# A change to a kernel

A Trainium2 kernel in raw Bass. Each change is traced through the code before it is run; then its result is given, and at the end why.

## The inputs

From the reference program:

~~~python
D_MODEL = 1024
BATCH = 1
SEQ = 512
DEPTH = 1
CHUNK = 64
RET_HEADS = 4
RET_QK_DIM = 256
RET_V_DIM = 256
RET_QK = RET_HEADS * RET_QK_DIM
RET_V = RET_HEADS * RET_V_DIM
POOL_WINDOWS = (2, 4, 8, 16)
POOL_GROUPS = 4
POOL_GROUP_DIM = 256
POOL_WIDTH = POOL_GROUPS * POOL_GROUP_DIM
N_BRANCH = 2
IN_WIDTH = 2 * RET_QK + 2 * RET_V + POOL_WIDTH + N_BRANCH * D_MODEL
D_FF = 2816
ROPE_BASE = 10000.0
NORM_EPS = 1e-6
FFN_RES_WEIGHT = 0.5
D_MIX = D_MODEL
D_CONV = D_MIX // 2
CONV_GROUPS = 8
CONV_GROUP_DIM = D_CONV // CONV_GROUPS
CONV_WIDTH = 3
GDN_HEADS = 4
GDN_HEAD_DIM = (D_MIX - D_CONV) // GDN_HEADS
GDN_WIDTH = GDN_HEADS * GDN_HEAD_DIM
GDN_CONV_WIDTH = 4
GDN_CHUNK = 64
D_IN_PROJ = 3 * D_CONV + 4 * GDN_WIDTH + 2 * GDN_HEADS
_drawn_inputs = setup_inputs
def setup_inputs(seed=0):
    out = dict(first_inputs(seed))
    for name, value in second_inputs(seed + 1).items():
        if name != "x":
            out[name + "_2"] = value
    return out
def setup_inputs(seed=0):
    import zlib
    import numpy as np
    out = dict(_drawn_inputs(seed))
    spreads = {}
    factors = {'norm_ffn1': 3.792,
     'norm_mix': 2.679,
     'gate_bias': 8.0,
     'pool_scale': 4.948,
     'norm_ffn2': 5.662,
     'gdn_dt_bias_2': 64.0,
     'gdn_out_norm_2': 3.844,
     'ffn2_norm_2': 3.477,
     'gdn_A_log_2': 8.0}
    for name, (base, spread) in spreads.items():
        noise = np.random.default_rng([zlib.crc32(name.encode()), seed]).standard_normal(out[name].shape)
        drawn = base * np.exp(spread * noise) if base else spread * noise
        out[name] = __import__('jax').numpy.asarray(drawn.astype(out[name].dtype))
    for name, factor in factors.items():
        out[name] = (out[name] * factor).astype(out[name].dtype)
    return out
~~~

## The kernel

This version passes the check below. Parts that the changes do not touch are left out, as marked.

~~~python
from contextlib import ExitStack
import numpy as np
import concourse.bass as bass
from concourse import mybir
F32 = mybir.dt.float32
F32R = mybir.dt.float32r
ALU = mybir.AluOpType
ACT = mybir.ActivationFunctionType
P = 128
S = 512
D = 1024
KD = D // P
FF = 2816
KF = FF // P
EPS = 1e-6
NT = S // P
HEADS = 4
DK = 256
W2 = 128
POOL = (2, 4, 8, 16)
PADP = 16
HI_SLOTS = 4
LIMIT = 212512
# ... lines 24 to 30 stand in the diff
          ("ffn2_in0", 42 - 3 * NPLAIN[2]), ("ffn2_out0", 12), ("ffn2_in1", 35), ("ffn2_out1", 10), ("gdn", 28), ("mo_conv", 4),
          ("mix2_out", 4), ("ffn3_in0", 42 - 3 * NPLAIN[3]), ("ffn3_out0", 12), ("ffn3_in1", 35), ("ffn3_out1", 10)]
FIRST, NB = {}, 0
for _name, _count in PHASES:
# ... lines 35 to 37 left out
for _name, _count in PHASES:
    OUT0[_name] = _n
    _n += 4 * NPLAIN[int(_name[3])] * _name.endswith("0") if "_in" in _name and _name.startswith("ffn") else 8 if "_out" in _name else {"pool_mix": 8, "mo_conv": 8}.get(_name, _count)
PRODUCTS = ("p1", "p6", "p2", "p7", "p5", "p4", "p3")
P1, P6, P2, P7, P5, P4, P3 = range(7)
T2, U3, U4, U1 = range(4)
HALVES = (6, 5)
FACTOR = {"w_ab": 1, "g": 2, "e_q": 3, "keys": 4}
NDOUBLE = 4 * sum(HALVES)
def doubles(f, p):
    first, n, found = sum(HALVES) * f + (HALVES[0] if p else 0), FIRST[f"ffn{f}_in{p}"], []
    for i in range(HALVES[p]):
        plain = p == 0 and i < NPLAIN[f]
# ... lines 51 to 57 left out
HID_COUNT = {d: sum(1 if plain else 2 for e, n0, plain in ALL[:d + 1]) for d in UNIT0}
OUT_SEQ, OUT_END = [], []
for _p in range(2):
    _nk = 2 * HALVES[_p]
# ... lines 62 to 73 left out
RAW, LO, LOADS, LOADED, FREED = {}, {}, [], {}, {}
# ... lines 75 to 84 left out
    after, _free[slot] = _free[slot], NB
# ... lines 86 to 167 left out
RING = {job: int(bank) for job, bank in zip([job for job in PE_ORDER if job[0] in BANKED and job not in
                                             [("ab", (part,)) for part in range(1, 4)]], BANKS)}
VEC = {}
NV = 0
# ... lines 172 to 187 left out
TAIL_PE = {("done", 0): 1, ("sum", 0): 2, ("done", 1): 3, ("spread", 0): 4, ("spread2", 0): 5,
           ("sum", 1): 6, ("spread", 1): 7, ("spread2", 1): 8}
# ... lines 190 to 196 left out
def build(nc, weights, x_t, vectors, const0, const1, const2, out):
    with ExitStack() as ctx:
        top = [0]
        def sbuf_at(name, offset, shape, dt=F32):
            with ExitStack() as c:
                if offset:
                    c.enter_context(nc.sbuf_tensor(name + "_below", [P, offset // 4], F32))
                t = c.enter_context(nc.sbuf_tensor(name, [P] + list(shape), dt))
            size = 4 * int(np.prod(shape))
            top[0] = max(top[0], offset + size)
            return t, offset + (size + 31) // 32 * 32
        def sem(name):
            return ctx.enter_context(nc.semaphore(name))
        at = 0
        h, at = sbuf_at("h", at, [KD, S])
        x_hi, at = sbuf_at("x_hi", at, [KD, S], F32R)
        x_lo, at = sbuf_at("x_lo", at, [KD, S], F32R)
        wide = 4 * TILES * P
        w_at = [at + i * wide for i in range(4)]
        at += 4 * wide
        w_hi, at = sbuf_at("w_hi", at, [HI_SLOTS, TILES * P], F32R)
        square_r, _ = sbuf_at("square_r", at, [2, S], F32R)
        square, at = sbuf_at("square", at, [2, S])
        sumsq, at = sbuf_at("sumsq", at, [S])
        root, at = sbuf_at("root", at, [8])
        inv, at = sbuf_at("inv", at, [8])
        rstd, at = sbuf_at("rstd", at, [S])
        vec, at = sbuf_at("vec", at, [NV])
        cst, at = sbuf_at("cst", at, [NC0])
# ... lines 226 to 231 stand in the diff
        hid_lo, a = sbuf_at("hid_lo", a, [2 * HALVES[0], S], F32R)
        f_tmp, _ = sbuf_at("f_tmp", a, [2, S])
        f_up, a = sbuf_at("f_up", a, [2, S])
        f_gate, a = sbuf_at("f_gate", a, [2, S])
        sumsq2, a = sbuf_at("sumsq2", a, [S])
        r_one, a = sbuf_at("r_one", a, [S])
        square2_r, _ = sbuf_at("square2_r", a, [2, S], F32R)
        square2, a = sbuf_at("square2", a, [2, S])
        xm_hi, a = sbuf_at("xm_hi", a, [KD // 2, 4, S // 2], F32R)
        xm_f, _ = sbuf_at("xm_f", a, [KD // 2, 4, S // 2])
        xm_lo, a = sbuf_at("xm_lo", a, [KD // 2, 4, S // 2], F32R)
# ... lines 243 to 258 left out
        v_tok, a = sbuf_at("v_tok", a, [NT, D])
# ... lines 260 to 304 left out
        sums = ctx.enter_context(nc.psum_tensor("sums", [P, S], F32))
        mixbs = ctx.enter_context(nc.psum_tensor("mixbs", [P, 3, S], F32))
        acc = [accs[:, i, :] for i in range(4)]
        mixb = [mixbs[:, i, :] for i in range(3)]
        r_a, r_b, r_c = accs[:, 0:2, 0:S // 2], accs[:, 2:4, 0:S // 2], mixbs[:, 0:2, 0:S // 2]
        t1, t2 = slice(0, S // 2), slice(S // 2, S)
        ones, ident = cst[:, C_ONES:C_ONES + P], cst[:, C_IDENT:C_IDENT + P]
# ... lines 312 to 317 stand in the diff
            i = 16 * SMALL.index(name)
            return small[:, i:i + 16]
        def per_head(name, c):
            i = 16 * SMALL.index(name) + 4 * c
            return small[:, i:i + 4].unsqueeze(2).to_broadcast([P, HEADS, P])
        def halves(t, odd, lane):
            return t[:, odd::2, 2 * lane * P:2 * (lane + 1) * P]
# ... lines 325 to 338 left out
        b22_done = sem("b22_done")
        xm_hi_done = sem("xm_hi_done")
# ... lines 341 to 346 left out
        h_added = sem("h_added")
# ... lines 348 to 356 left out
        sq_done = sem("sq_done")
        sq_summed = sem("sq_summed")
        x_hi_done = sem("x_hi_done")
        x_done = sem("x_done")
        summed = sem("summed")
        rooted = sem("rooted")
        normed = sem("normed")
        spread = sem("spread")
# ... lines 365 to 371 stand in the diff
        h_final = sem("h_final")
        zeroed = sem("zeroed")
        dve_step = sem("dve_step")
# ... lines 375 to 473 left out
        def counter(engine, semaphore):
            count = [0]
            def step(instruction):
                count[0] += 1
                instruction.then_inc(semaphore, 1)
                engine.wait_ge(semaphore, count[0])
            return step
        SUM = {}
        for name in (["norm0", "norm1"] + [f"ret{i}" for i in range(HEADS)] + ["norm2", "norm3", "norm3b",
# ... lines 483 to 489 stand in the diff
        for name in (["norm0", "norm1"] + [f"ret{i}" for i in range(HEADS)] + ["norm2", "norm3", "norm3b", "norm4",
                     "norm5"]):
            SPLIT[name] = len(SPLIT)
        GAIN = ["norm_ffn1", "norm_mix", "norm_ffn2", "ffn1_norm_2", "mix_norm_2", "ffn2_norm_2", None]
        FFN_NORM = [0, 2, 3, 5]
# ... lines 495 to 499 left out
        def hid_of(d):
            first = 2 * (d % sum(HALVES) - (HALVES[0] if d % sum(HALVES) >= HALVES[0] else 0))
# ... lines 502 to 504 left out
        def _(sp):
            def load(i):
                slot, after = LOADS[i]
                if after >= 0:
                    sp.wait_ge(block_done, after + 1)
# ... lines 510 to 530 left out
        def _(pe):
# ... lines 532 to 553 left out
            def norm_sum(name, sources, wait, value):
                pe.wait_ge(wait, value)
                if SUM[name]:
                    pe.wait_ge(rooted, SUM[name])
# ... lines 558 to 563 left out
                last.then_inc(summed, 1)
            def split_sum(name, pair=None):
# ... lines 566 to 569 left out
                if SUM[name]:
                    pe.wait_ge(rooted, SUM[name])
# ... lines 572 to 576 left out
                pe.matmul(sums[:, :], ones_r[:, :], pair[:, 0, :], start=False, stop=True).then_inc(summed, 1)
# ... lines 578 to 582 left out
            def operands(i, k):
                even, odd = 2 * k, 2 * k + 1
# ... lines 585 to 592 left out
            def quadrants(f, d, n0, drain):
                for i in range(7):
# ... lines 595 to 618 left out
                    for u in range(2):
                        for k in range(KD // 2):
                            if i == P6 and u == 0 and d % sum(HALVES) == NPLAIN[f]:
# ... lines 622 to 626 left out
            def plain_first(f, n, a):
                r = FFN_NORM[f]
                for k in range(KD):
# ... lines 630 to 633 left out
                        take_block(n)
                        take_bank(a)
                    last = product(n, k, acc[0], x_hi[:, k, :], x_lo[:, k, :], k == 0, k == KD - 1)
                last.then_inc(block_done, 1)
# ... lines 638 to 643 stand in the diff
            def out_tiles(f, p):
                first, out0, ds = FIRST[f"ffn{f}_out{p}"], OUT0[f"ffn{f}_out{p}"], [x[0] for x in doubles(f, p)]
                for g, (m, k) in enumerate(OUT_SEQ[p]):
                    if f == 3 and p == 1 and m == KD - 1:
# ... lines 648 to 662 left out
                    last = product(n, g % 8, acc[m % 4], hid_hi[:, k, :], hid_lo[:, k, :], k == 0, k == 2 * HALVES[p] - 1)
# ... lines 664 to 667 left out
            def ffn(f):
                for p in range(2):
                    drain = OUT0[f"ffn{f}_in{p}"]
                    for i, (d, n0, plain) in enumerate(doubles(f, p)):
                        if plain and i == 0:
                            plain_first(f, n0, drain)
                        elif plain:
                            for b in range(4):
                                dense(n0 + b, drain + b, x_hi, x_lo)
# ... lines 677 to 680 left out
            def last_sum(t):
                if t == 0:
                    pe.wait_ge(rooted, SUM["norm5"] + 1)
# ... lines 684 to 729 left out
            def take(job, semaphore, value):
                at = RING[job]
                if at in emptied:
                    pe.wait_ge(*emptied[at])
                elif at < 2:
                    pe.wait_ge(drained, OUT0["gdn"])
                emptied[at] = (semaphore, value)
# ... lines 737 to 1045 left out
        def _(act):
            def split(n):
                if n >= NB:
                    return
                if n >= HI_SLOTS:
                    act.wait_ge(block_done, n - HI_SLOTS + 1)
                if n in DOUBLE_AT:
                    d, i = DOUBLE_AT[n]
                    if i in (P1, P2, P4):
                        slot, count = LOADED[d, {P1: "a11", P2: "a12", P4: "a22"}[i]]
                        act.wait_ge(loaded[slot], 16 * count)
                    else:
                        act.wait_ge(w_summed, 4 * SEVEN[d] + {P7: 1, P6: 2, P3: 3, P5: 4}[i])
                else:
                    slot, count = LOADED[n]
                    act.wait_ge(loaded[slot], 16 * count)
                act.activation(w_hi[:, n % HI_SLOTS, :], w_raw[RAW[n]][:, :], ACT.Copy).then_inc(hi_split, 1)
            def square_of(r, m):
                i = KD * r + m
                if i >= 2:
# ... lines 1066 to 1090 stand in the diff
                m = KD - 1
                act.wait_ge(sq_summed, 7 * KD - 2)
                halves = [slice(t * S // 2, (t + 1) * S // 2) for t in range(2)]
                def square_half(t):
                    act.wait_ge(tail_dve, TAIL_DVE["h", t])
                    act.activation(square[:, 1, halves[t]], h[:, m, halves[t]], ACT.Square).then_inc(tail_act, 1)
                    act.activation(h[:, m, halves[t]], h[:, m, halves[t]], ACT.Copy,
                                   scale=vcol("final_norm_2", m)).then_inc(y_scaled, 1)
                def root_half(t):
                    act.wait_ge(tail_pe, TAIL_PE["sum", t])
                    act.activation(root[:, 2 * t:2 * t + 2], sums[:, 2 * t:2 * t + 2], ACT.Sqrt, scale=1.0 / D,
                                   bias=eps).then_inc(tail_act, 1)
                def copy_half(t):
                    act.wait_ge(tail_pe, TAIL_PE["spread2", t])
                    act.activation(rstd[:, halves[t]], mixb[2][:, 0:S // 2], ACT.Copy).then_inc(tail_act, 1)
# ... lines 1106 to 1111 left out
            def round_sum(name, whole, semaphore, value, pair=None):
                pair = square_r if pair is None else pair
                act.wait_ge(semaphore, value)
                act.activation(pair[:, 1, :], whole, ACT.Copy).then_inc(sum_hi, 1)
            def round_norm(r):
                round_sum(f"norm{r}", sumsq[:, :], sq_summed, KD * (r + 1))
            def round_ret(hd):
                round_sum(f"ret{hd}", square[:, 0, :], ret_normed, 3 * hd + 1)
            def take_root(name, scale, out):
                act.wait_ge(summed, SUM[name] + 1)
                act.activation(out, sums[:, 0:out.shape[-1]], ACT.Sqrt, scale=scale, bias=eps).then_inc(rooted, 1)
            def silu_plain(d, u):
# ... lines 1124 to 1159 stand in the diff
                split(n0 + 5)
            def ffn(f):
                after = [1, 3, 4, 6][f]
                for p in range(2):
                    for i, (d, n0, plain) in enumerate(doubles(f, p)):
# ... lines 1165 to 1168 left out
                        if i == (0 if p else NPLAIN[f]):
# ... lines 1170 to 1173 left out
                        act.activation(f_s[:, :, :], r_a, ACT.Copy).then_inc(f_acted, 1)
# ... lines 1175 to 1186 left out
                    for u in range(2 * HALVES[p]):
# ... lines 1188 to 1191 left out
                        if p:
                            for m in range(KD):
                                if OUT_END[p][m] // 8 == u:
                                    if after == 6 and m == KD - 1:
# ... lines 1196 to 1198 left out
            def round_hidden(d):
                if d in SEVEN:
                    act.wait_ge(hid_done, HID_COUNT[d] - 1)
                else:
                    act.wait_ge(drained, OUT0[f"ffn{d // sum(HALVES)}_in0"] + 4 * (d % sum(HALVES)) + 4)
                act.activation(hid_hi[:, hid_of(d), :], hid_f[:, hid_of(d), :], ACT.Copy).then_inc(hid_hi_done, 1)
            def gated_mix(phase, sig0):
                first, out0 = FIRST[phase], OUT0[phase]
                branch = 0 if phase == "ret_up" else 1
                for j, (kind, m) in enumerate(GATED):
                    split(first + j + LEAD)
                    if kind == "gate":
# ... lines 1211 to 1214 left out
                        act.activation(m_sig[:, m % 2, :], m_tmp[:, m % 2, :], ACT.Sigmoid,
                                       bias=vcol("gate_bias", KD * branch + m)).then_inc(m_sig_done, 1)
                        if phase == "ret_up" and m == 0:
                            ret_tail_split(HEADS - 1)
                    elif phase == "ret_up":
                        act.wait_ge(merged_sum, m + 1)
                        act.activation(merged_hi[:, m, :], merged1[:, m, :], ACT.Copy).then_inc(merged_hi_done, 1)
            def ret_tail_root(hd):
                take_root(f"ret{hd}", 1.0 / DK, sumsq[:, :])
            def ret_tail_split(hd):
                for e in range(2):
                    act.wait_ge(ret_gated, 2 * hd + e + 1)
                    act.activation(mix_hi[:, 2 * hd + e, :], r_raw[:, e, :], ACT.Copy).then_inc(mix_hi_done, 1)
# ... lines 1228 to 1230 left out
            act.activation(w_hi[:, 0, 0:BEGIN], w_raw[RAW[0]][:, 0:BEGIN], ACT.Copy).then_inc(w_split_begun, 1)
            act.wait_ge(tables_loaded, 16)
            for i, (begin, end) in enumerate(X_PARTS):
                act.wait_ge(x_loaded[i], 16)
                for m in range(begin, end):
                    act.activation(x_hi[:, m, :], h[:, m, :], ACT.Copy, scale=vcol("norm_ffn1", m)).then_inc(x_hi_done, 1)
                if i == 0:
                    act.wait_ge(loaded[RAW[0]], 16)
                    act.activation(w_hi[:, 0, BEGIN:], w_raw[RAW[0]][:, BEGIN:], ACT.Copy).then_inc(hi_split, 1)
            split(1)
            for m in range(KD):
# ... lines 1242 to 1244 left out
                act.activation(pair[:, m % 2, :], h[:, m, :], ACT.Square).then_inc(sq_done, 1)
# ... lines 1246 to 1248 left out
            act.activation(ones_r[:, :], ones, ACT.Copy).then_inc(rounded, 1)
            ffn(0)
            n, a = FIRST["pool_in"], OUT0["pool_in"]
            def pooled_split(j):
                act.wait_ge(pool_out_done, j + 1)
                act.activation(pooled_hi[:, j, :], p_out[:, j % 2, :], ACT.Copy).then_inc(pooled_hi_done, 1)
# ... lines 1255 to 1262 left out
            for g in range(4):
                split(n + g + LEAD)
                act.wait_ge(block_done, n + g + 1)
                for m in range(2):
                    j = 2 * g + m
                    act.activation(mix_hi[:, j, :], acc[(a + j) % 4][:, :], ACT.Copy,
                                   scale=vcol("pool_scale", j)).then_inc(mix_hi_done, 1)
            gated_mix("pool_up", 0)
            n, a = FIRST["heads"], OUT0["heads"]
            for hd in range(HEADS):
# ... lines 1273 to 1286 left out
                for e in range(2):
# ... lines 1288 to 1292 left out
                    act.activation(square[:, e, :], bank[:, :], ACT.Square).then_inc(ret_copied, 1)
# ... lines 1294 to 1298 left out
            act.activation(w_ab[:, :, 0:8], vcol("w_ab", 0, 64).rearrange("p (k n) -> p k n", k=KD),
                           ACT.Copy).then_inc(rounded, 1)
# ... lines 1301 to 1303 left out
            step = counter(act, act_step)
# ... lines 1305 to 1313 left out
            def ab_copy(i):
                act.wait_ge(ab_done, 1)
                act.activation(c_gate[0:16, 0, :], ring[RING["ab", (0,)]][0:16, :], ACT.Copy).then_inc(ab_copied, 1)
            def ab_functions(i):
# ... lines 1318 to 1322 left out
                act.activation(sm("lnw"), sm("u"), ACT.Ln, bias=one).then_inc(ab_act, 1)
# ... lines 1324 to 1330 left out
            def group_round(i):
                act.wait_ge(k2_loaded, 16)
                act.activation(group_r[:, :], k2c[:, C_GROUP:C_GROUP + P], ACT.Copy).then_inc(group_done, 1)
# ... lines 1334 to 1349 left out
            def square_q(hd):
# ... lines 1351 to 1353 left out
                act.activation(square[:, hd % 2, :], q_t[:, hd, :], ACT.Square).then_inc(l2_sq, 1)
            def key_root(i):
                act.wait_ge(k_norm2, NT)
                act.activation(sm("nk"), sm("nk"), ACT.Sqrt, bias=eps).then_inc(k_rooted, 1)
# ... lines 1358 to 1363 left out
            def key_copy(hd):
                act.wait_ge(k_turned, hd + 1)
                act.activation(k_tk[:, :, hd, :], bank_of("turnk", hd)[:, 0:NT - 1, :], ACT.Copy).then_inc(k_copied, 1)
# ... lines 1367 to 1369 left out
            def scores_turned(c):
                act.wait_ge(a_turned, c + 1)
                act.activation(chunk(decay_a, c), bank_of("turna", c), ACT.Copy).then_inc(at_copied, 1)
            def new_copy(c):
                act.wait_ge(vn_done, c + 1)
                act.activation(v_tk[:, c, :, :], bank_of("vn", c), ACT.Copy).then_inc(vn_copied, 1)
            def query_scale(c):
# ... lines 1377 to 1379 left out
                for hd in range(HEADS):
                    last = act.activation(chunk(lower_x, c)[:, hd, :], bank[:, hd, :], ACT.Copy,
                                          scale=sm("e_cum")[:, 4 * c + hd:4 * c + hd + 1])
# ... lines 1383 to 1389 left out
            def out_root(c):
                act.wait_ge(om_done, c + 1)
                m = sm("msq")[:, 4 * c:4 * c + 4]
                act.activation(m, m, ACT.Sqrt).then_inc(o_rooted, 1)
            def out_hi(c):
                act.wait_ge(o_gated, c + 1)
                act.activation(chunk(gdn_hi, c), chunk(z_t, c), ACT.Copy).then_inc(o_hi, 1)
            def conv_square(i):
# ... lines 1398 to 1401 left out
                act.activation(square[:, i % 2, :], c_y[:, i % 2, :], ACT.Square).then_inc(c_sq, 1)
            def conv_round(i):
                act.wait_ge(c_sq, i + 1)
                act.activation(c_gate_r[:, i % 2, :], square[:, i % 2, :], ACT.Copy).then_inc(c_round, 1)
            def conv_root(i):
                act.wait_ge(c_mean, i + 1)
                act.activation(c_gate[:, i % 2, :], c_gate[:, i % 2, :], ACT.Sqrt).then_inc(c_root, 1)
            def first_tap(ci):
# ... lines 1410 to 1413 left out
                act.activation(c_acc[:, ci % 2, :], c_raw[:, ci % 2, 1:1 + S], ACT.Copy,
                               scale=vcol("gdn_conv_w_2", HEADS * "qkv".index(name[0]) + int(name[1]))).then_inc(tap_done, 1)
            def conv_first_tap(i):
# ... lines 1417 to 1420 left out
                act.activation(c_acc[:, i % 2, :], c_raw[:, i % 2, 2:2 + S], ACT.Copy,
                               scale=vcol("conv_short_w_2", i)).then_inc(c_tap_done, 1)
            def conv_hi(i):
# ... lines 1424 to 1427 left out
                act.activation(final_hi[:, i, :], c_y[:, i % 2, :], ACT.Copy).then_inc(c_hi, 1)
# ... lines 1429 to 1437 left out
            def mixed_square(m):
                act.wait_ge(sq_summed, KD * 5 + m - 1)
                act.activation(square[:, m % 2, :], h[:, m, :], ACT.Square).then_inc(sq_done, 1)
            for m in range(KD):
                act.wait_ge(drained, a + m + 1)
                act.activation(x_hi[:, m, :], h[:, m, :], ACT.Copy, scale=vcol("ffn2_norm_2", m)).then_inc(x_hi_done, 1)
# ... lines 1444 to 1453 left out
        def _(dve):
            step = counter(dve, dve_step)
            def weight_sum(d, name):
# ... lines 1457 to 1478 left out
                dve.tensor_tensor(out, one, two, ALU.add).then_inc(w_summed, 1)
            def split(n):
                if n >= NB:
                    return
                dve.wait_ge(hi_split, n + 1)
                if n in DOUBLE_AT:
                    d, i = DOUBLE_AT[n]
                    if i == P6 and FREED[d, "lo6"] >= 0:
                        dve.wait_ge(block_done, FREED[d, "lo6"] + 1)
                dve.tensor_tensor(w_lo[LO[n]][:, :], w_raw[RAW[n]][:, :], w_hi[:, n % HI_SLOTS, :].bitcast(F32),
                                  ALU.subtract).then_inc(lo_split, 1)
# ... lines 1490 to 1495 left out
                        weight_sum(d, {P1: "s2", P2: "s4", P7: "s1"}[i])
            def prepare(n):
                before(n)
# ... lines 1499 to 1505 stand in the diff
                dve.tensor_tensor(xm_f[:, j, U1, :], h[:, 2 * j, t1], h[:, 2 * j, t2], ALU.subtract)
                dve.wait_ge(x_mixed, 12 * f + 3 * j + 1)
                dve.scalar_tensor_tensor(xm_f[:, j, T2, :], h[:, 2 * j, t1], even, xm_f[:, j, U3, :], ALU.mult,
                                         ALU.subtract).then_inc(x_mixed, 1)
                dve.wait_ge(x_mixed, 12 * f + 3 * j + 2)
                dve.scalar_tensor_tensor(xm_f[:, j, U4, :], h[:, 2 * j + 1, t1], odd, xm_f[:, j, T2, :], ALU.mult,
                                         ALU.subtract).then_inc(x_mixed, 1)
# ... lines 1513 to 1527 stand in the diff
                dve.wait_ge(END[end], value)
                dve.scalar_tensor_tensor(f_tmp[:, m % 2, :], acc[m % 4], 0.5, rstd[:, :], ALU.mult,
                                         ALU.mult).then_inc(drained, 1)
# ... lines 1531 to 1537 stand in the diff
                dve.tensor_tensor(pair[:, 0, :], whole, pair[:, 1, :].bitcast(F32), ALU.subtract).then_inc(sum_lo, 1)
            def rest_norm(r):
                rest_sum(f"norm{r}", sumsq[:, :])
            def add_ret(hd):
                dve.wait_ge(ret_copied, 2 * hd + 2)
                dve.tensor_tensor(square[:, 0, :], square[:, 0, :], square[:, 1, :], ALU.add).then_inc(ret_normed, 1)
            def rest_ret(hd):
                dve.wait_ge(ret_normed, 3 * hd + 1)
                rest_sum(f"ret{hd}", square[:, 0, :])
            def last_tile():
                m, a = KD - 1, OUT0["ffn3_out1"] + KD - 1
                def evacuate_half(t):
                    half = slice(t * S // 2, (t + 1) * S // 2)
                    dve.wait_ge(tail_pe, TAIL_PE["done", t])
                    step(dve.scalar_tensor_tensor(f_tmp[:, m % 2, half], acc[(a + t) % 4][:, half], 0.5, rstd[:, half],
                                                  ALU.mult, ALU.mult))
                    dve.tensor_tensor(h[:, m, half], h[:, m, half], f_tmp[:, m % 2, half], ALU.add).then_inc(tail_dve, 1)
# ... lines 1555 to 1570 left out
            def invert_root(name, r):
                dve.wait_ge(rooted, SUM[name] + 1)
                dve.reciprocal(r, r).then_inc(normed, 1)
                dve.wait_ge(normed, WIDE[name] + 1)
            def token_copy(i):
                dve.wait_ge(tok_turned, i + 1)
                dve.tensor_copy(rtok[:, 0:4], sums[:, 0:4]).then_inc(tok_copied, 1)
# ... lines 1578 to 1585 left out
            def gate_plain(d, n, a, u):
                dve.wait_ge(block_done, n + 1)
                dve.tensor_tensor(f_gate[:, u, :], acc[2 * u], rstd[:, :], ALU.mult).then_inc(drained, 1)
            def up_plain(d, n, a, u):
                dve.wait_ge(block_done, n + 1)
# ... lines 1591 to 1638 stand in the diff
                    for i, (d, n0, plain) in enumerate(doubles(f, p)):
                        a = OUT0[f"ffn{f}_in{p}"] + 4 * i
# ... lines 1641 to 1648 stand in the diff
                        split(n0 + P2)
                        prepare(n0 + P7)
                        if d - 1 in SEVEN:
# ... lines 1652 to 1654 left out
                        dve.tensor_tensor(f_gate[:, :, t2], r_b, f_s[:, :, :], ALU.subtract).then_inc(quad, 1)
                        prepare(n0 + P5)
                        dve.wait_ge(block_done, n0 + P2 + 1)
                        dve.tensor_tensor(f_gate[:, :, t1], r_a, rstd[:, :].unsqueeze(1).to_broadcast([P, 2, S])[:, :, t1],
                                          ALU.mult).then_inc(quad, 1)
                        prepare(n0 + P4)
                        dve.wait_ge(block_done, n0 + P7 + 1)
                        dve.tensor_tensor(f_up[:, :, t2], r_b, f_s[:, :, :], ALU.subtract).then_inc(quad, 1)
                        if i:
                            hidden_rest(d - 1)
                        prepare(n0 + P3)
                        dve.wait_ge(block_done, n0 + P5 + 1)
                        dve.wait_ge(quad, made(d, "u3"))
                        dve.tensor_tensor(f_up[:, :, t2], f_up[:, :, t2], r_c, ALU.subtract).then_inc(quad, 1)
                        prepare(n0 + 7)
                        dve.wait_ge(block_done, n0 + P4 + 1)
                        dve.tensor_tensor(f_up[:, :, t1], r_b, f_s[:, :, :], ALU.subtract).then_inc(quad, 1)
                        prepare(n0 + 8)
                        dve.wait_ge(block_done, n0 + P3 + 1)
                        dve.wait_ge(quad, made(d, "u2"))
                        dve.tensor_tensor(f_gate[:, :, t2], r_c, f_gate[:, :, t2], ALU.subtract).then_inc(quad, 1)
                        dve.wait_ge(quad, made(d, "c12"))
                        dve.tensor_tensor(f_gate[:, :, t2], f_gate[:, :, t2],
                                          rstd[:, :].unsqueeze(1).to_broadcast([P, 2, S])[:, :, t2],
                                          ALU.mult).then_inc(quad, 1)
                    first = FIRST[f"ffn{f}_out{p}"]
                    for u in range(2 * HALVES[p]):
                        prepare(first + u + LEAD)
# ... lines 1683 to 1686 left out
                        for m in range(KD):
                            if OUT_END[p][m] // 8 != u:
                                continue
                            if f == 3 and p == 1 and m == KD - 1:
# ... lines 1691 to 1698 stand in the diff
                first, out0 = FIRST[phase], OUT0[phase]
                for j, (kind, m) in enumerate(GATED):
                    if phase == "ret_up" and j == 0:
                        add_ret(HEADS - 1)
# ... lines 1703 to 1708 left out
                    if kind == "gate":
# ... lines 1710 to 1713 left out
                        dve.tensor_tensor(m_tmp[:, m % 2, :], bank, rstd[:, :], ALU.mult).then_inc(drained, 1)
# ... lines 1715 to 1721 left out
                    else:
                        dve.tensor_tensor(m_tmp[:, m % 2, :], bank, m_sig[:, m % 2, :], ALU.mult).then_inc(drained, 1)
                        dve.wait_ge(drained, out0 + j + 1)
                        dve.tensor_tensor(merged1[:, m, :], merged1[:, m, :], m_tmp[:, m % 2, :],
                                          ALU.add).then_inc(merged_sum, 1)
# ... lines 1727 to 1729 left out
            def ret_tail_inverse(hd):
                invert_root(f"ret{hd}", sumsq[:, :])
# ... lines 1732 to 1737 left out
                    dve.wait_ge(mix_hi_done, KD + j + 1)
                    dve.tensor_tensor(mix_lo[:, j, :], r_raw[:, e, :], mix_hi[:, j, :].bitcast(F32),
                                      ALU.subtract).then_inc(mix_done, 1)
            dve.wait_ge(w_split_begun, 1)
# ... lines 1742 to 1747 stand in the diff
                    dve.wait_ge(hi_split, 1)
                    dve.tensor_tensor(w_lo[LO[0]][:, BEGIN:], w_raw[RAW[0]][:, BEGIN:], w_hi[:, 0, BEGIN:].bitcast(F32),
                                      ALU.subtract).then_inc(lo_split, 1)
            split(1)
            for m in range(KD):
                dve.wait_ge(sq_done, m + 1)
                pair = square if m % 4 < 2 else square2
                if m == 0:
                    dve.tensor_copy(sumsq[:, :], pair[:, 0, :]).then_inc(sq_summed, 1)
                else:
                    dve.wait_ge(sq_summed, m)
                    dve.tensor_tensor(sumsq[:, :], sumsq[:, :], pair[:, m % 2, :], ALU.add).then_inc(sq_summed, 1)
# ... lines 1760 to 1767 left out
            for b in range(16):
# ... lines 1769 to 1771 left out
                if b == 0:
                    rest_norm(1)
                    split(n + 1 + LEAD)
                    invert_root("norm1", rstd[:, :])
# ... lines 1776 to 1778 left out
                if b % 8 < 4:
# ... lines 1780 to 1782 left out
                    dve.tensor_tensor(p_raw[:, j % 2, PADP:], acc[(a + b) % 4][:, :], rstd[:, :],
# ... lines 1784 to 1853 left out
            for m in range(KD):
                prepare(n + m + LEAD)
                dve.wait_ge(block_done, n + m + 1)
                dve.tensor_tensor(h[:, m, :], acc[(a + m) % 4][:, :], h[:, m, :], ALU.add).then_inc(drained, 1)
# ... lines 1858 to 1871 left out
            def norm_inverse(i):
                dve.wait_ge(rooted, SUM["norm4"] + 1)
                dve.reciprocal(rstd[:, :], eps_t[:, :]).then_inc(normed, 1)
                dve.wait_ge(normed, WIDE["norm4"] + 1)
# ... lines 1876 to 1921 left out
            def query_eps(i):
                dve.wait_ge(l2_summed, HEADS)
                dve.tensor_scalar(sm("e_q"), sums[:, 16:32], W2 * EPS, W2 * EPS * EPS, ALU.mult,
                                  ALU.add).then_inc(factors, 1)
            def evacuate(j):
# ... lines 1927 to 1929 left out
                bank, scale = acc[j % 2][:, :], rstd[:, :]
# ... lines 1931 to 1939 left out
                elif kind == "c":
# ... lines 1941 to 1943 left out
                    out, scale = c_gate[:, u, :], rstd2[:, :]
                elif kind == "h":
# ... lines 1946 to 1949 left out
                    out, scale = c_raw[:, u, 4:], c_gate[:, u, :]
                else:
# ... lines 1952 to 1956 left out
                    out, scale = c_y[:, u, :], c_acc[:, u, :]
                dve.tensor_tensor(out, bank, scale, ALU.mult).then_inc(drained, 1)
# ... lines 1959 to 1970 left out
            def merge(i):
# ... lines 1972 to 1978 left out
                dve.tensor_tensor(h[:, i, :], acc[out % 2][:, :], h[:, i, :], ALU.add).then_inc(drained, 1)
            def rows(c):
# ... lines 1981 to 1985 left out
                dve.scalar_tensor_tensor(e, e, 0.0, over_heads(C_FUTURE), ALU.min, ALU.add).then_inc(diff_done, 1)
# ... lines 1987 to 2003 left out
            def pair_lower(lane):
# ... lines 2005 to 2007 left out
                dve.tensor_tensor(two(pair_lt, lane), turned, halves(lower_x, 1, lane), ALU.add).then_inc(lt_copied, 1)
            def first_inverse(lane):
# ... lines 2010 to 2012 left out
                dve.tensor_tensor(v, v, ident_h, ALU.add).then_inc(y_step[lane], 1)
# ... lines 2014 to 2041 left out
            def value_scale(hd):
# ... lines 2043 to 2045 left out
                scale = ch("beta_n")[:, :, hd].unsqueeze(2).to_broadcast([P, NT, W2])
                dve.tensor_tensor(v_tk[:, :, hd, :], bank, scale, ALU.mult).then_inc(v_scaled, 1)
# ... lines 2048 to 2065 left out
            def out_add(c):
# ... lines 2067 to 2069 left out
                else:
                    dve.wait_ge(oq_done, c)
                    dve.wait_ge(r_done, c)
                    dve.tensor_tensor(chunk(level_mp, c), bank_of("av", c), chunk(lower_x, c), ALU.add).then_inc(o_done, 1)
            def out_mean(c):
# ... lines 2075 to 2077 left out
                dve.scalar_tensor_tensor(m, m, 1.0 / W2, sm("e_q")[:, 4 * c:4 * c + 4], ALU.mult,
                                         ALU.add).then_inc(om_done, 1)
# ... lines 2080 to 2108 left out
            def conv_mean(i):
                dve.wait_ge(spread, i + 1)
                dve.scalar_tensor_tensor(c_gate[:, i % 2, :], ring[RING["csum", (i,)]][:, :], 1.0 / 64, eps_t[:, :],
                                         ALU.mult, ALU.add).then_inc(c_mean, 1)
# ... lines 2113 to 2135 left out
            for m in range(KD):
# ... lines 2137 to 2140 left out
                dve.tensor_tensor(h[:, m, :], acc[(a + m) % 4][:, :], h[:, m, :], ALU.add).then_inc(drained, 1)
# ... lines 2142 to 2149 left out
        def _(pool):
            step = counter(pool, pool_step)
            def add_square(r, m):
                i = KD * r + m
                pool.wait_ge(sq_done, i + 1)
                if m == 0:
                    if r:
                        pool.wait_ge(summed, SUM[f"norm{r}"] if r < 6 else len(SUM))
                    pool.tensor_copy(sumsq[:, :], square[:, 0, :]).then_inc(sq_summed, 1)
                else:
                    pool.wait_ge(sq_summed, i)
                    pool.tensor_tensor(sumsq[:, :], sumsq[:, :], square[:, m % 2, :], ALU.add).then_inc(sq_summed, 1)
                if r == 3:
                    pool.wait_ge(sq2_done, m + 1)
                    if m == 0:
                        pool.tensor_copy(sumsq2[:, :], square2[:, 0, :]).then_inc(sq2_summed, 1)
                    else:
                        pool.wait_ge(sq2_summed, m)
                        pool.tensor_tensor(sumsq2[:, :], sumsq2[:, :], square2[:, m % 2, :],
                                           ALU.add).then_inc(sq2_summed, 1)
            def ffn(f):
                if f == 2:
                    pool.wait_ge(normed, WIDE["norm3"] + 1)
                    pool.wait_ge(x_mixed, 12 * f + 12)
                    for m in range(KD):
                        pool.tensor_tensor(h[:, m, :], h[:, m, :], r_one[:, :], ALU.mult).then_inc(h_final, 1)
# ... lines 2176 to 2178 left out
                if f == 3:
                    for t in range(2):
                        half = slice(t * S // 2, (t + 1) * S // 2)
                        pool.wait_ge(tail_act, TAIL_ACT["copy", t])
                        for m in POOL_LAST:
                            pool.wait_ge(y_scaled, m + 1)
                            pool.tensor_tensor(h[:, m, half], h[:, m, half], rstd[:, half], ALU.mult).then_inc(h_final, 1)
# ... lines 2186 to 2188 left out
            pool.wait_ge(summed, SUM["norm1"] + 1)
# ... lines 2190 to 2211 left out
            for hd in range(HEADS):
                o = a + 6 * hd
                for pair in range(2):
# ... lines 2215 to 2217 left out
                    pool.tensor_tensor(qk[:, 2 * pair + 1, :], rot[:, 2, :], rot[:, 3, :], ALU.add).then_inc(rotated, 1)
# ... lines 2219 to 2229 left out
            pool.wait_ge(summed, SUM["norm4"] + 1)
# ... lines 2231 to 2344 left out
~~~

## The check

Each version is built for the chip and then run in the instruction-level simulator with its race detector on. The run must end, and the outputs must be finite and agree with the reference within bounds. A version can fail by a data race, a semaphore race, a deadlock, NaN or inf, wrong values, a read of memory that it has not written, or a refusal by the build. The simulator fills memory that was never written with NaN and refuses most reads of bytes that still belong to an earlier tile.

## Change 1, to the kernel above

~~~diff
--- before.py
+++ after.py
@@ -24,7 +24,7 @@
 MIX_END = 197632
 LEAD = 2
 TILES = 8
-NPLAIN = (2, 1, 2, 1)
+NPLAIN = (2, 2, 2, 2)
 PHASES = [("ffn0_in0", 42 - 3 * NPLAIN[0]), ("ffn0_out0", 12), ("ffn0_in1", 35), ("ffn0_out1", 10), ("pool_in", 4), ("v", 4), ("pool_in2", 4),
           ("v2", 4), ("pool_mix", 4), ("pool_up", 16), ("heads", 24), ("ret_up", 16), ("mix_out", 8),
           ("ffn1_in0", 42 - 3 * NPLAIN[1]), ("ffn1_out0", 12), ("ffn1_in1", 35), ("ffn1_out1", 10),
@@ -226,6 +226,7 @@
         rtok, at = sbuf_at("rtok", at, [8])
         w_ab, at = sbuf_at("w_ab", at, [KD, 16], F32R)
         ones_r, at = sbuf_at("ones_r", at, [P], F32R)
+        gain3, at = sbuf_at("gain3", at, [KD])
         arena = (at + 2047) // 2048 * 2048
         hid_hi, a = sbuf_at("hid_hi", arena, [2 * HALVES[0], S], F32R)
         hid_f, _ = sbuf_at("hid_f", a, [2 * HALVES[0], S])
@@ -312,6 +313,8 @@
         eps, one = cst[:, C_EPS:C_EPS + 1], cst[:, C_ONE:C_ONE + 1]
         def vcol(name, j, n=1):
             return vec[:, VEC[name] + j:VEC[name] + j + n]
+        def gain_of(r, m):
+            return gain3[:, m:m + 1] if r == 3 else vcol(GAIN[r], m)
         SMALL = ["g", "beta", "z", "nz", "u", "w", "lnw", "eq", "d", "cum", "total", "e_cum", "e_left", "e_total",
                  "neg_a", "ab4", "nk", "n2", "beta_n", "beta_n2", "read", "e_q", "msq"]
         def sm(name):
@@ -365,7 +368,6 @@
         c_normed = sem("c_normed")
         hid_hi_done = sem("hid_hi_done")
         hid_done = sem("hid_done")
-        chained = sem("chained")
         sq2_done = sem("sq2_done")
         sq2_summed = sem("sq2_summed")
         h_chain = sem("h_chain")
@@ -483,7 +485,7 @@
                      "norm4"] + ["norm5"]):
             SUM[name] = len(SUM)
         WIDE = {}
-        for name in (["norm0", "norm1"] + [f"ret{i}" for i in range(HEADS)] + ["norm2", "norm3", "norm3b", "norm4",
+        for name in (["norm0", "norm1"] + [f"ret{i}" for i in range(HEADS)] + ["norm2", "norm3b", "norm3", "norm4",
                      "norm5"]):
             WIDE[name] = len(WIDE)
         SPLIT = {}
@@ -638,6 +640,7 @@
                 dense(n + 1, a + 1, x_hi, x_lo, middle=(lambda: split_sum(f"norm{r}")) if f else None,
                       at={1: 2, 2: 0, 3: 4}.get(f, 0))
                 if f == 2:
+                    pe.wait_ge(h_chain, 1)
                     split_sum("norm3b", square2_r)
                 dense(n + 2, a + 2, x_hi, x_lo, middle=None if f else lambda: split_sum("norm0"))
                 dense(n + 3, a + 3, x_hi, x_lo)
@@ -1066,25 +1069,24 @@
                     act.wait_ge(sq_summed, i - 1)
                 act.activation(square[:, m % 2, :], h[:, m, :], ACT.Square).then_inc(sq_done, 1)
             def twin(r, j):
-                act.activation(xm_f[:, j, U3, :], h[:, 2 * j + 1, t2], ACT.Copy, scale=vcol(GAIN[r], 2 * j + 1)).then_inc(b22_done, 1)
+                act.activation(xm_f[:, j, U3, :], h[:, 2 * j + 1, t2], ACT.Copy, scale=gain_of(r, 2 * j + 1)).then_inc(b22_done, 1)
             def round_mixed(f, j):
                 act.wait_ge(x_mixed, 12 * f + 3 * j + 3)
                 act.activation(xm_hi[:, j, T2:U1, :], xm_f[:, j, T2:U1, :], ACT.Copy)
                 act.activation(xm_hi[:, j, U1, :], xm_f[:, j, U1, :], ACT.Copy,
-                               scale=vcol(GAIN[FFN_NORM[f]], 2 * j)).then_inc(xm_hi_done, 1)
+                               scale=gain_of(FFN_NORM[f], 2 * j)).then_inc(xm_hi_done, 1)
             def residual(r, m, ready):
                 act.wait_ge(*ready)
                 square_of(r, m)
-                if r == 3:
-                    act.wait_ge(chained, m + 1)
                 if r == 6:
                     act.activation(h[:, m, :], h[:, m, :], ACT.Copy, scale=vcol("final_norm_2", m)).then_inc(y_scaled, 1)
                     return
-                act.activation(x_hi[:, m, :], h[:, m, :], ACT.Copy, scale=vcol(GAIN[r], m)).then_inc(x_hi_done, 1)
+                act.activation(x_hi[:, m, :], h[:, m, :], ACT.Copy, scale=gain_of(r, m)).then_inc(x_hi_done, 1)
                 if r == 3:
                     if m >= 2:
                         act.wait_ge(sq2_summed, m - 1)
-                    act.activation(square2[:, m % 2, :], h[:, m, :], ACT.Square).then_inc(sq2_done, 1)
+                    act.activation(square2[:, m % 2, :], h[:, m, :], ACT.Square,
+                                   scale=vcol("norm_final", m)).then_inc(sq2_done, 1)
                 if r in FFN_NORM and m % 2:
                     twin(r, m // 2)
             def last_tile():
@@ -1124,36 +1126,38 @@
                 act.activation(f_gate[:, u, :], f_gate[:, u, :], ACT.Silu).then_inc(f_acted, 1)
             def plain_first(f, d, n0, a):
                 r = FFN_NORM[f]
+                round_norm(r)
+                if f == 2:
+                    round_sum("norm3b", sumsq2[:, :], sq2_summed, KD, square2_r)
                 if f:
-                    round_norm(r)
                     split(n0 + 2)
+                split(n0 + 3)
+                if f:
+                    round_mixed(f, 0)
+                split(n0 + 4)
+                take_root(f"norm{r}", 1.0 / D, r_one[:, :] if f == 2 else rstd[:, :])
+                if f == 2:
+                    act.wait_ge(h_chain, 2)
+                    act.activation(rstd[:, :], rstd[:, :], ACT.Sqrt).then_inc(rooted, 1)
                 if f == 0:
-                    round_norm(0)
                     for j in range(KD // 2):
                         twin(0, j)
-                if f == 2:
-                    round_sum("norm3b", sumsq2[:, :], sq2_summed, KD, square2_r)
-                round_mixed(f, 0)
-                split(n0 + 3)
-                round_mixed(f, 1)
-                take_root(f"norm{r}", 1.0 / D, r_one[:, :] if f == 2 else rstd[:, :])
-                if f == 2:
-                    act.wait_ge(h_chain, 1)
-                    act.activation(rstd[:, :], rstd[:, :], ACT.Sqrt, scale=1.0 / D, bias=eps).then_inc(rooted, 1)
-                split(n0 + 4)
                 act.wait_ge(drained, a + 1)
                 silu_plain(d, 0)
-                round_mixed(f, 2)
-                split(n0 + 5)
+                round_mixed(f, 1 if f else 0)
                 act.wait_ge(drained, a + 3)
                 silu_plain(d, 1)
-                round_mixed(f, 3)
+                split(n0 + 5)
+                round_mixed(f, 2 if f else 1)
             def plain_next(f, d, n0, a):
                 split(n0 + 2)
                 round_hidden(d - 1)
+                round_mixed(f, 3 if f else 2)
                 act.wait_ge(drained, a + 1)
                 silu_plain(d, 0)
                 split(n0 + 3)
+                if f == 0:
+                    round_mixed(f, 3)
                 split(n0 + 4)
                 act.wait_ge(drained, a + 3)
                 silu_plain(d, 1)
@@ -1499,7 +1503,7 @@
                 split(n)
             def mix_tokens(f, j):
                 r = FFN_NORM[f]
-                even, odd = vcol(GAIN[r], 2 * j), vcol(GAIN[r], 2 * j + 1)
+                even, odd = gain_of(r, 2 * j), gain_of(r, 2 * j + 1)
                 dve.wait_ge(b22_done, 4 * f + j + 1)
                 dve.scalar_tensor_tensor(xm_f[:, j, U3, :], h[:, 2 * j, t2], even, xm_f[:, j, U3, :], ALU.mult,
                                          ALU.subtract).then_inc(x_mixed, 1)
@@ -1513,15 +1517,12 @@
             def mixed_rest(f, j):
                 dve.wait_ge(xm_hi_done, 4 * f + j + 1)
                 dve.tensor_tensor(xm_lo[:, j, T2:U1, :], xm_f[:, j, T2:U1, :], xm_hi[:, j, T2:U1, :].bitcast(F32), ALU.subtract)
-                dve.scalar_tensor_tensor(xm_lo[:, j, U1, :], xm_f[:, j, U1, :], vcol(GAIN[FFN_NORM[f]], 2 * j),
+                dve.scalar_tensor_tensor(xm_lo[:, j, U1, :], xm_f[:, j, U1, :], gain_of(FFN_NORM[f], 2 * j),
                                          xm_hi[:, j, U1, :].bitcast(F32), ALU.mult, ALU.subtract).then_inc(xm_done, 1)
             def rest_of(r, m):
                 dve.wait_ge(x_hi_done, KD * r + m + 1)
-                dve.scalar_tensor_tensor(x_lo[:, m, :], h[:, m, :], vcol(GAIN[r], m), x_hi[:, m, :].bitcast(F32),
+                dve.scalar_tensor_tensor(x_lo[:, m, :], h[:, m, :], gain_of(r, m), x_hi[:, m, :].bitcast(F32),
                                          ALU.mult, ALU.subtract).then_inc(x_done, 1)
-            def chain(m):
-                dve.wait_ge(sq_done, KD * 3 + m + 1)
-                dve.tensor_scalar(h[:, m, :], h[:, m, :], vcol("norm_final", m), None, ALU.mult).then_inc(chained, 1)
             def add_tile(f, p, m):
                 out0 = OUT0[f"ffn{f}_out{p}"]
                 end, value = tile_end(f, p, m)
@@ -1531,7 +1532,11 @@
                 if f == 2 and p == 0 and m == 0:
                     dve.wait_ge(h_final, KD)
                 dve.wait_ge(drained, out0 + m + 1)
-                dve.tensor_tensor(h[:, m, :], h[:, m, :], f_tmp[:, m % 2, :], ALU.add).then_inc(h_added, 1)
+                if f == 2 and p == 0:
+                    dve.scalar_tensor_tensor(h[:, m, :], h[:, m, :], vcol("norm_final", m), f_tmp[:, m % 2, :], ALU.mult,
+                                             ALU.add).then_inc(h_added, 1)
+                else:
+                    dve.tensor_tensor(h[:, m, :], h[:, m, :], f_tmp[:, m % 2, :], ALU.add).then_inc(h_added, 1)
             def rest_sum(name, whole, pair=None):
                 pair = square_r if pair is None else pair
                 dve.wait_ge(sum_hi, SPLIT[name] + 1)
@@ -1591,48 +1596,60 @@
                 dve.wait_ge(f_acted, 2 * d + u + 1)
                 tile = hid_of(d).start + u
                 dve.tensor_tensor(hid_f[:, tile, :], acc[2 * u + 1], f_gate[:, u, :], ALU.mult).then_inc(drained, 1)
+            def chained_roots():
+                dve.wait_ge(summed, SUM["norm3"] + 1)
+                dve.tensor_scalar(rstd[:, :], sums[:, :], EPS / D, EPS * EPS, ALU.mult, ALU.add).then_inc(h_chain, 1)
+                dve.wait_ge(summed, SUM["norm3b"] + 1)
+                dve.wait_ge(h_chain, 1)
+                dve.scalar_tensor_tensor(rstd[:, :], sums[:, :], 1.0 / D, rstd[:, :], ALU.mult, ALU.add).then_inc(h_chain, 1)
+                invert_root("norm3b", rstd[:, :])
             def plain_first(f, d, n0, a):
                 r = FFN_NORM[f]
                 if f:
-                    rest_norm(r)
-                    prepare(n0 + 2)
-                if f == 0:
-                    rest_norm(0)
+                    mix_tokens(f, 0)
+                rest_norm(r)
                 if f == 2:
                     rest_sum("norm3b", sumsq2[:, :], square2_r)
-                mix_tokens(f, 0)
+                if f:
+                    prepare(n0 + 2)
                 prepare(n0 + 3)
-                mix_tokens(f, 1)
-                mixed_rest(f, 0)
-                invert_root(f"norm{r}", r_one[:, :] if f == 2 else rstd[:, :])
+                if f:
+                    mix_tokens(f, 1)
+                prepare(n0 + 4)
                 if f == 2:
-                    dve.wait_ge(summed, SUM["norm3b"] + 1)
-                    step(dve.tensor_tensor(rstd[:, :], sums[:, :], r_one[:, :], ALU.mult))
-                    dve.tensor_tensor(rstd[:, :], rstd[:, :], r_one[:, :], ALU.mult).then_inc(h_chain, 1)
-                    invert_root("norm3b", rstd[:, :])
-                    step(dve.tensor_tensor(rstd[:, :], rstd[:, :], r_one[:, :], ALU.mult))
+                    chained_roots()
+                else:
+                    invert_root(f"norm{r}", rstd[:, :])
                 gate_plain(d, n0, a, 0)
-                prepare(n0 + 4)
-                mix_tokens(f, 2)
-                mixed_rest(f, 1)
                 up_plain(d, n0 + 1, a, 0)
+                if f:
+                    mixed_rest(f, 0)
+                else:
+                    mix_tokens(f, 0)
                 gate_plain(d, n0 + 2, a, 1)
+                mix_tokens(f, 2 if f else 1)
                 prepare(n0 + 5)
-                mix_tokens(f, 3)
-                mixed_rest(f, 2)
+                mixed_rest(f, 1 if f else 0)
                 up_plain(d, n0 + 3, a, 1)
             def plain_next(f, d, n0, a):
                 prepare(n0 + 2)
+                mix_tokens(f, 3 if f else 2)
                 gate_plain(d, n0, a, 0)
                 hidden_rest(d - 1)
-                if d % sum(HALVES) == 1:
-                    mixed_rest(f, 3)
                 prepare(n0 + 3)
+                mixed_rest(f, 2 if f else 1)
+                if f == 0:
+                    mix_tokens(f, 3)
                 up_plain(d, n0 + 1, a, 0)
+                if f == 2:
+                    invert_root("norm3", r_one[:, :])
                 prepare(n0 + 4)
                 gate_plain(d, n0 + 2, a, 1)
+                mixed_rest(f, 3 if f else 2)
                 prepare(n0 + 5)
                 up_plain(d, n0 + 3, a, 1)
+                if f == 0:
+                    mixed_rest(f, 3)
             def ffn(f):
                 after = [1, 3, 4, 6][f]
                 for p in range(2):
@@ -1641,8 +1658,6 @@
                         if plain:
                             (plain_next if i else plain_first)(f, d, n0, a)
                             continue
-                        if p == 0 and i == 1:
-                            mixed_rest(f, 3)
                         before(n0 + P2)
                         if i and d - 1 in SEVEN:
                             hidden(d - 1)
@@ -1691,8 +1706,6 @@
                                 last_tile()
                                 continue
                             add_tile(f, p, m)
-                            if p and after == 3:
-                                chain(m)
                             if p and after != 6:
                                 rest_of(after, m)
             def gated_mix(phase, sig0):
@@ -1742,6 +1755,7 @@
             dve.tensor_tensor(w_lo[LO[0]][:, 0:BEGIN], w_raw[RAW[0]][:, 0:BEGIN], w_hi[:, 0, 0:BEGIN].bitcast(F32),
                               ALU.subtract).then_inc(w_split_begun, 1)
             dve.wait_ge(tables_loaded, 16)
+            dve.tensor_tensor(gain3[:, :], vcol("norm_final", 0, KD), vcol("ffn1_norm_2", 0, KD), ALU.mult)
             for m in range(KD):
                 rest_of(0, m)
                 if m == 0:
~~~

### Trace

1. Hunks, in order.
 - `NPLAIN` becomes (2,2,2,2): ffn1 and ffn3 turn one seven-product tile into a plain one. Block counts, `OUT0`, `SEVEN` and slots follow.
 - `gain3` [128, 8] is added before the arena.
 - `gain_of(r, m)` reads `gain3` for r == 3.
 - `chained` is removed.
 - `WIDE` swaps norm3 and norm3b.
 - PE waits for `h_chain` 1 before `split_sum("norm3b")`.
 - ACT: `gain_of` in the residual, twin and mixed code; `square2` gains scale `norm_final`; `plain_first` and `plain_next` are reordered.
 - DVE: `chain` is removed; `add_tile` for f == 2, p == 0 multiplies `h` by `norm_final`; `chained_roots` is new; both plain routines are reordered; two calls go from `ffn`; `gain3` is written at the start.

2. Counts for `NPLAIN`. Six pair tiles give 42 - 3·2 = 36 blocks: 2·4 + 4·7 = 36. `OUT0` grows by 4 drains each for ffn1 and ffn3, so every later bank index modulo 4 or 2 is unchanged. `gate_plain` uses `acc[2 * u]`, which needs a multiple of 4 at the phase start; a shift of 4 preserves that. The slot tables of lines 62-84 are left out, but ffn0 and ffn2 already ran with 2.

3. Is `gain3` legal and written in time? It is 32 bytes; `vec` size and the arena end are not printed, so no total can be formed. The write is `dve.tensor_tensor(gain3[:, :], vcol("norm_final", 0, KD), vcol("ffn1_norm_2", 0, KD), ALU.mult)` after `tables_loaded` 16, with both inputs SBUF [128, 8]. It has no increment. First reads are at r == 3, in ffn1's last output phase. ACT gets there through waits on increments of much later DVE instructions. The Trainium skill's PSUM page calls the VectorE queue strict FIFO, and its VectorE page says the next op normally starts only after the pipe empties, with the warning that an adjacent read-after-write is still unsafe. This read is not adjacent: DVE has many ops and waits on its own semaphores (`normed`, `drained`) in between. No stale read is found.

4. Algebra without `chain`. Formerly `h` became h·nf. Now `x_hi` and `x_lo` use h·gain3 = h·nf·ffn1_norm_2, the twin and `mix_tokens` use the same gains, and U1 = h[t1] - h[t2] gets gain3 at rounding on both engines. `square2` is (nf·h)², because the ACTIVATE scale applies before the function. Pool makes h·r_one; `add_tile` then makes h·r_one·nf + f_tmp. It does so for p == 0 only, once for each of 8 tiles, after `h_final` KD. p == 1 just adds. Each tile gets nf exactly once.

5. Roots. The old result was r1/sqrt(ms2·r1² + eps) with r1² = 1/(ms + eps). The new one is 1/sqrt(ms2 + eps·ms + eps²), which is equal. The code has `EPS / D, EPS * EPS`, then `1.0 / D` added, then a bare Sqrt, then a reciprocal. 1e-12 is a normal fp32 number. The values agree.

6. Bank `sums` across norm3 and norm3b. DVE reads it after `summed` SUM+1 and increments `h_chain`; ACT reads it into `r_one` and increments `rooted`. PE overwrites only after `rooted` and `h_chain` 1. The second DVE read increments `h_chain` to 2, ACT waits for 2 before its Sqrt and increments `rooted`, and norm4's matmul waits for that. Every write is ordered with both readers.

7. Do ACT and DVE read that bank together? Nothing orders the two reads. The skill's PSUM page warns that reads against reads collide on silicon. In this program DVE first waits for `hi_split` n0+5 and then does a 1024-column subtraction, while ACT after that split goes straight to `take_root`; norm3's sum sits at the start of block n0+1 (`at` is 0). The 512-column ACT read should be finished first if `summed` is already up. That is timing, not a guard, so a risk stays; as memory accesses, two reads do not race.

8. Could the new PE wait deadlock? PE finishes n0 and n0+1, then waits for `h_chain` 1. DVE reaches it after `prepare(n0 + 4)`, which needs ACT `split(n0 + 4)`, which needs `block_done` n0+1, that is, block n0. ACT before it does `round_mixed(f, 0)`, fed by DVE's leading `mix_tokens(f, 0)`. The load and low-half slots of n0+4 depend on lines left out; a need for n0 or n0+1 is met. Both norm roundings come before these on ACT and DVE, so `sum_hi` and `sum_lo` are supplied.

9. f >= 1 by hand. DVE: mix0, rest, prepare 2, 3, mix1, prepare 4, root, gate0, up0, rest0, gate1, mix2, prepare 5, rest1, up1. ACT: round norm, split 2, 3, round_mixed0, split 4, root, silu0, round_mixed1 (x_mixed 12f+6, from mix1), silu1, split 5, round_mixed2 (12f+9, from mix2). Every wait looks back. Next tile: split 6, `round_hidden`, round_mixed3 (12f+12) against DVE prepare 6, mix3, gate0, `hidden_rest`; then rest2, up0, rest3. This closes too.

10. f == 0. ACT posts the four twins after the root; DVE's mix0 comes after up0, which from ACT needs only silu0. round_mixed0 waits for 3, and DVE gives it before gate1. silu1 then split 5 precede round_mixed1; DVE does gate1, mix1, prepare 5, rest0. Second tile: mix2 precedes round_mixed2; mix3 comes before up0 and round_mixed3 after split 3; rest2 and rest3 follow. Split 2 lies in lines left out, as its guard `if f` is unchanged. No cycle.

11. `WIDE`. `normed` now rises first for norm3b in `chained_roots`, then for norm3 in `plain_next`. Pool waits `WIDE["norm3"] + 1`, so it sees the inverted `r_one`, and `x_mixed` 12f+12 means no DVE read of `h` is left. ACT's squares and twins precede `b22_done`, on which mixing waited. The removed `chained` wait only guarded DVE's scaling of `h`, which is gone. Removing the two `step` calls lowers count and wait together.

12. `xm_hi` and `xm_lo` overwrites. `round_mixed(f, 0)` follows `split(n0 + 3)`, hence block n0 done, so PE is past the earlier FFN. `mixed_rest(f, 0)` follows `up_plain`, later still. xm is completed before the first seven-product tile's reads.

13. Weighing: no certain fault. The riskiest new access is DVE's read of `sums` in `chained_roots`; its overwrite is closed by `pe.wait_ge(h_chain, 1)`, while the parallel ACT read is only apart in time. Slots and arena space are unseen. The forecast is a pass.

Verdict before the run: it passes the check (chance of passing: 76 in 100).

### Result

The version failed with a data race.

~~~text
PsumBankConflict: PSUM bank conflict (core 0): DVE READ(sums) and the earlier Activation READ(sums) both use PSUM bank 4, partitions 0-31, and nothing orders them: the earlier instruction is Activation instruction #537 and engine DVE is only synchronized with Activation instructions through #536.
Prior Instruction I-15880 : ACT Activation wait:S[summed]>=8 out=[dt.float32@r_one_set:[[512, 128], [1, 512]]] in=[dt.float32@sums_set:[[512, 128], [1, 512]], dt.float32@cst_set+256:[[322, 128], [1, 1]], 0.0009765625, 0] func=ActivationFunctionType.Sqrt  update:S[rooted]++1
Current Instruction I-19032 : DVE TensorScalarPtr wait:S[summed]>=8 out=[dt.float32@rstd_set:[[512, 128], [1, 512]]] in=[dt.float32@sums_set:[[512, 128], [1, 512]], 0.0000000009765625, 0.000000000001] op0=AluOpType.mult reverse0=False op1=AluOpType.add reverse1=False apply_transpose=False is_tensor_scalar_addr=False is_scalar_tensor_tensor=False is_tensor_tensor_scan=False negate_second_output=False  update:S[h_chain]++1
  Fil
~~~

## Trying a fix

Step 7 found it: `take_root` for norm3 (Activation I-15880, #537) and `chained_roots` (DVE I-19032) both read `sums`, bank 4, after only `summed>=8`. DVE knows Activation through #536. A wait on `rooted`, already raised by that read, orders them. The message is cut after its last field.

~~~diff
--- before.py
+++ after.py
@@ -1599,4 +1599,5 @@
             def chained_roots():
                 dve.wait_ge(summed, SUM["norm3"] + 1)
+                dve.wait_ge(rooted, SUM["norm3"] + 1)
                 dve.tensor_scalar(rstd[:, :], sums[:, :], EPS / D, EPS * EPS, ALU.mult, ALU.add).then_inc(h_chain, 1)
                 dve.wait_ge(summed, SUM["norm3b"] + 1)
~~~

`rooted` reaches 8 when Activation #537 has finished, so DVE's read follows it. ACT needs nothing further from DVE between `split(n0 + 4)` and that root, so no cycle forms. The later `rooted` increment waits for `h_chain` 2, after this wait. PE still waits for both readers before norm3b overwrites the bank. The remaining risk is a second fault hidden by this early stop, in the reordered mixing or the left-out slot tables. Chance of passing: 80 in 100.

The patched version passed the check.

The pass confirms that DVE's wait on `rooted` closes the reported conflict and that the reordered mixing and slots pass too; it was not run on a chip. The patch cures the fault. The kept `summed` wait adds no order, since `rooted` already implies it. The two reads can no longer overlap. The other place is ACT: a wait for `h_chain` 1 before norm3's `take_root`, which no run tested.

## Why change 1 failed

The message and the Trainium skill's PSUM page give the rule: two engines on one bank and quadrant must be ordered, reads against reads included. Before the change, norm3's sum had ACT as its only reader, and DVE read norm3b's only after `invert_root` had waited for `rooted`. On a chip the page measured simultaneous ScalarE and VectorE reads as `PSUM_COLLISION` with mostly wrong data; whether these two would overlap was not run.

The trace in hindsight. Step 7 went wrong. It found the exact pair, wrote "Nothing orders the two reads", cited the collision warning, and then closed with "as memory accesses, two reads do not race". The timing argument about the 1024-column subtraction supplies no order: when `summed` arrives late, it releases both engines together. Step 13 carried this into "no certain fault", although the order is missing even where the reads happen not to overlap.

Step 6 covers PE's writes against the readers; it leaves the readers unordered.

Step 12 has a wrong count. `split(n0 + 3)` waits for `block_done` >= n0, so the last block known done is n0-1, not n0. That still puts PE past the earlier FFN. The patched version passed with these orders otherwise unchanged, and no second fault showed.

To carry over. When a change gives a PSUM bank a second reading engine on the same quadrant, require an order between the two engines' reads, directly or through other waits, such as one engine's wait on the other's completion increment. A shared wait on the producer's semaphore does not order the two reads against each other, and reads against reads count as a conflict.
